# A change to a kernel

A Trainium2 kernel in Tile. Each change is traced through the code before it is run; then its result is given, and at the end why.

## The inputs

From the reference program:

~~~python
D_MODEL = 1024
BATCH = 1
SEQ = 512
DEPTH = 1
CHUNK = 64
Q_BLOCK = 2 * CHUNK
HEAD_DIM = 64
N_FOX_HEADS = 8
N_SB_HEADS = 8
FOX_WIDTH = N_FOX_HEADS * HEAD_DIM
SB_WIDTH = N_SB_HEADS * HEAD_DIM
MIX_WIDTH = FOX_WIDTH + SB_WIDTH
IN_COLS = 3 * FOX_WIDTH + N_FOX_HEADS + 3 * SB_WIDTH
PEER_HEADS = 8
PEER_N_KEYS = 128
PEER_N_EXPERTS = PEER_N_KEYS * PEER_N_KEYS
PEER_TOPK = 16
PEER_D_KEY = 256
PEER_HALF = PEER_D_KEY // 2
PEER_TOKEN_BLOCK = 128
N_MOD = 6
EPS = 1e-6
MIX_WIDTH_2 = D_MODEL
N_HEADS = (MIX_WIDTH_2 // 2) // HEAD_DIM
N_KV_HEADS = 2
ATTN_WIDTH = N_HEADS * HEAD_DIM
KV_WIDTH = N_KV_HEADS * HEAD_DIM
CONV_CH = MIX_WIDTH_2 - ATTN_WIDTH
CONV_GROUPS = CONV_CH // HEAD_DIM
CONV_W = 31
IN_WIDTH = ATTN_WIDTH + 2 * KV_WIDTH + 2 * CONV_CH
Q_BLOCK_2 = 128
GRID_W = 64
ROPE_THETA = 10000.0
ROPE_AXIS_DIM = HEAD_DIM // 2
N_KEYS = 128
N_EXPERTS = N_KEYS * N_KEYS
PEER_DQ = 256
TOKEN_CHUNK = 128
_drawn_inputs = setup_inputs
def setup_inputs(seed=0):
    out = dict(first_inputs(seed))
    for name, value in second_inputs(seed + 1).items():
        if name != "x":
            out[name + "_2"] = value
    return out
def setup_inputs(seed=0):
    import zlib
    import numpy as np
    out = dict(_drawn_inputs(seed))
    spreads = {}
    factors = {'norm1_g_2': 3.218,
     'q_norm_g_2': 8.0,
     'k_norm_g_2': 8.0,
     'conv_b_2': 14.29,
     'conv_ln_g_2': 12.583,
     'conv_ln_b_2': 23.917,
     'norm2_g_2': 9.659,
     'final_g_2': 8.253}
    for name, (base, spread) in spreads.items():
        noise = np.random.default_rng([zlib.crc32(name.encode()), seed]).standard_normal(out[name].shape)
        drawn = base * np.exp(spread * noise) if base else spread * noise
        out[name] = __import__('jax').numpy.asarray(drawn.astype(out[name].dtype))
    for name, factor in factors.items():
        out[name] = (out[name] * factor).astype(out[name].dtype)
    return out
~~~

## The kernel

This version passes the check below. Parts that the changes do not touch are left out, as marked.

~~~python
from contextlib import ExitStack
import concourse.bass as bass
import concourse.tile as tile
from concourse import mybir
from concourse._compat import with_exitstack
from concourse.masks import make_identity
F32 = mybir.dt.float32
F32R = mybir.dt.float32r
BF = mybir.dt.bfloat16
F16 = mybir.dt.float16
I32 = mybir.dt.int32
U32 = mybir.dt.uint32
AF = mybir.ActivationFunctionType
OP = mybir.AluOpType
AX = mybir.AxisListType
PSUM = bass.MemoryType.PSUM
DRAM = bass.MemoryType.DRAM
P = 128
T = 512
NT = T // P
D = 1024
KC = D // P
EPS = 1e-6
BIG = 1e30
def f32(ap):
    return ap.bitcast(F32)
class Split:
    def __init__(self, hi, lo):
        self.hi, self.lo = hi, lo
    def __getitem__(self, k):
        return Split(self.hi[k], self.lo[k])
class Env:
    pass
def mm3(nc, out, a, b, start, stop):
    nc.tensor.matmul(out, a.hi, b.hi, start=start, stop=False)
    nc.tensor.matmul(out, a.hi, b.lo, start=False, stop=False)
    nc.tensor.matmul(out, a.lo, b.hi, start=False, stop=stop)
def split_into(nc, hi, lo, src, eng=None):
    nc.scalar.activation(hi, src, AF.Copy)
    return (eng or nc.vector).tensor_tensor(lo, src, f32(hi), op=OP.subtract)
def stream(e, src, shape, eng=None):
    nc = e.nc
    raw = e.wpool.tile([P, 1024], F32, name="wraw", bufs=e.nraw)
    nc.sync.dma_start(raw, src)
    hi = e.wpool.tile([P, 1024], F32R, name="whi", bufs=e.nsplit)
    lo = e.wpool.tile([P, 1024], F32R, name="wlo", bufs=e.nsplit)
    e.lo_ins = split_into(nc, hi, lo, raw, eng)
    return Split(hi.rearrange("p (a b) -> p a b", a=shape[0]),
                 lo.rearrange("p (a b) -> p a b", a=shape[0]))
def feature_major(e, w_units, u, hT, eng=None):
    w = stream(e, w_units[u], (KC, P), eng)
    ps = e.psum.tile([P, T], F32, name="ps")
    for k in range(KC):
        mm3(e.nc, ps, w[:, k, :], hT[:, k, :], k == 0, k == KC - 1)
    return ps
def token_major(e, w_units, hT, n=512):
    nc = e.nc
    ps = [e.psum.tile([P, T], F32, name="ps") for _ in range(NT)]
    for kk in range(KC // 2):
        w = stream(e, w_units[kk], (2, 512))
        for k in range(2):
            for t in range(NT):
                mm3(nc, ps[t], hT[:, 2 * kk + k, t * P:(t + 1) * P], w[:, k, :],
                    kk == 0 and k == 0, kk == KC // 2 - 1 and k == 1)
    return ps
def inv_rms(e, out, x, scr):
    nc = e.nc
    ss = e.small.tile([P, 1], F32, name="ss")
    nc.scalar.activation(scr, x, AF.Square, accum_out=ss)
    ln = e.small.tile([P, 1], F32, name="lnss")
    nc.scalar.activation(ln, ss, AF.Ln, bias=e.eps, scale=1.0 / D)
    nc.scalar.activation(out, ln, AF.Exp, scale=-0.5)
def transposed_split(e, dst, y, t, gain, shift, back=None):
    nc = e.nc
    for half in range(2):
        ps = e.psum.tile([P, 4, P], F32, name="ps")
        for k in range(4):
            nc.tensor.transpose(ps[:, k, :], y[:, (4 * half + k) * P:(4 * half + k + 1) * P], e.ident)
        tmp = e.w2k().rearrange("p (a b) -> p a b", a=4)
        for k in range(4):
            kk = 4 * half + k
            if shift is None:
                nc.vector.tensor_scalar(tmp[:, k, :], ps[:, k, :], gain[:, kk:kk + 1], None, op0=OP.mult)
            else:
                nc.vector.tensor_scalar(tmp[:, k, :], ps[:, k, :], gain[:, kk:kk + 1],
                                        shift[:, kk:kk + 1], op0=OP.mult, op1=OP.add)
        s = (slice(None), slice(4 * half, 4 * half + 4), slice(t * P, (t + 1) * P))
        split_into(nc, dst.hi[s], dst.lo[s], tmp)
        if back is not None:
            ps = e.psum.tile([P, 4, P], F32, name="ps")
            for k in range(4):
                nc.tensor.transpose(ps[:, k, :], tmp[:, k, :], e.ident)
            nc.scalar.activation(back[:, half * 512:half * 512 + 512], ps.rearrange("p a b -> p (a b)"), AF.Copy)
def ada_block(e, w_ada, j, cact, acc):
    nc = e.nc
    for k in range(KC):
        raw = e.wpool.tile([P, 1024], F32, name="wraw", bufs=e.nraw)
        nc.sync.dma_start(raw, w_ada[k * P:(k + 1) * P, j * 1024:(j + 1) * 1024])
        if k == 0:
            nc.vector.tensor_scalar(acc, raw, cact[:, 0:1], None, op0=OP.mult)
        else:
            nc.vector.scalar_tensor_tensor(acc, raw, cact[:, k:k + 1], acc, op0=OP.mult, op1=OP.add)
def ada_features(e, out, acc, bias, j):
    nc = e.nc
    ps = e.psum.tile([P, T], F32, name="ps")
    for k in range(KC):
        nc.tensor.matmul(ps[:, k:k + 1], acc[:, k * P:(k + 1) * P], e.ones[:, 0:1], start=True, stop=True)
    nc.vector.tensor_tensor(out, ps[:, :KC], bias[:, j * KC:(j + 1) * KC], op=OP.add)
def ada_rows(e, out, acc):
    nc = e.nc
    for half in range(2):
        ps = e.psum.tile([P, T], F32, name="ps")
        s = slice(half * 512, (half + 1) * 512)
        nc.tensor.matmul(ps, e.ones, acc[:, s], start=True, stop=True)
        nc.vector.tensor_tensor(out[:, s], ps, out[:, s], op=OP.add)
def fox_head(e, h, qT, kT, v, fcol, fT, oT):
    nc = e.nc
    nfrow = e.w2k()
    pr = e.psum.tile([P, T], F32, name="ps")
    nc.tensor.matmul(pr, e.nident[:8, h:h + 1].to_broadcast([8, P]), fT, start=True, stop=True)
    nc.scalar.activation(nfrow, pr, AF.Copy)
    c, s = divmod(h, 2)
    r = slice(s * 64, s * 64 + 64)
    pT = [e.w2k() for k in range(NT)]
    for i in range(NT):
        W = (i + 1) * P
        ps = e.psum.tile([P, T], F32, name="ps")
        nc.tensor.matmul(ps[:, :W], qT[r, i * P:(i + 1) * P], kT[r, :W], start=True, stop=True)
        lg = e.w2k()
        nc.vector.scalar_tensor_tensor(lg[:, :W], ps[:, :W], fcol[:, i, h:h + 1], nfrow[:, :W],
                                       op0=OP.add, op1=OP.add)
        nc.gpsimd.affine_select(out=lg[:, i * P:W], in_=lg[:, i * P:W], pattern=[[-1, P]],
                                compare_op=OP.is_ge, fill=-BIG, base=0, channel_multiplier=1)
        mx = e.small.tile([P, 1], F32, name="mx")
        nc.vector.tensor_reduce(mx, lg[:, :W], axis=AX.X, op=OP.max, negate=True)
        l = e.small.tile([P, 1], F32, name="l")
        nc.scalar.activation(lg[:, :W], lg[:, :W], AF.Exp, bias=mx, accum_out=l)
        rl = e.small.tile([P, 1], F32, name="rl")
        nc.vector.reciprocal(rl, l)
        nc.vector.tensor_scalar(lg[:, :W], lg[:, :W], rl, None, op0=OP.mult)
        pt = e.psum.tile([P, T], F32, name="ps")
        for k in range(i + 1):
            nc.tensor.transpose(pt[:, k * P:(k + 1) * P], lg[:, k * P:(k + 1) * P], e.ident)
        for k in range(i + 1):
            if k % 2:
                nc.scalar.activation(pT[k][:, i * P:W], pt[:, k * P:(k + 1) * P], AF.Copy)
            else:
                nc.vector.tensor_copy(pT[k][:, i * P:W], pt[:, k * P:(k + 1) * P])
    for k in range(NT):
        nc.tensor.matmul(oT[r, k * P:], v[:, k, h * 64:(h + 1) * 64], pT[k][:, k * P:],
                         start=k == 0, stop=k == NT - 1, skip_group_check=True)
def sb_head(e, h, qT, kT, v, oT):
    nc = e.nc
    c, s = divmod(h, 2)
    r = slice(s * 64, s * 64 + 64)
    run = None
    for k in range(NT - 1, -1, -1):
        W = T - k * P
        q0 = k * P
        ps = e.psum.tile([P, T], F32, name="ps")
        nc.tensor.matmul(ps[:, :W], kT[r, q0:q0 + P], qT[r, q0:], start=True, stop=True)
        z = e.w2k()
        nc.scalar.activation(z[:, :W], ps[:, :W], AF.Copy)
        sp = e.w2k()
        nc.vector.scalar_tensor_tensor(sp[:, :W], z[:, :W], -1.0, z[:, :W], op0=OP.mult, op1=OP.min)
        nc.scalar.activation(sp[:, :W], sp[:, :W], AF.Exp)
        nc.scalar.activation(sp[:, :W], sp[:, :W], AF.Ln, bias=1.0)
        nc.vector.scalar_tensor_tensor(sp[:, :W], z[:, :W], 0.0, sp[:, :W], op0=OP.max, op1=OP.add)
        nc.gpsimd.affine_select(out=sp[:, :P], in_=sp[:, :P], pattern=[[1, P]],
                                compare_op=OP.is_ge, fill=0.0, base=-1, channel_multiplier=-1)
        pc = e.psum.tile([P, T], F32, name="ps")
        nc.tensor.matmul(pc[:, :W], e.tri, sp[:, :W], start=True, stop=run is None, skip_group_check=True)
        if run is not None:
            nc.tensor.matmul(pc[:, P:W], e.ones, run[:, q0 + P:], start=False, stop=True,
                             skip_group_check=True)
        if k:
            nrun = e.w2k()
            nc.gpsimd.tensor_copy(nrun[:, q0:q0 + P], sp[:, :P])
            if run is not None:
                nc.gpsimd.tensor_tensor(nrun[:, q0 + P:], sp[:, P:W], run[:, q0 + P:], op=OP.add)
            run = nrun
        a = e.w2k()
        nc.vector.tensor_tensor(a[:, :W], z[:, :W], pc[:, :W], op=OP.subtract)
        nc.scalar.activation(a[:, :W], a[:, :W], AF.Exp)
        nc.gpsimd.affine_select(out=a[:, :P], in_=a[:, :P], pattern=[[1, P]],
                                compare_op=OP.is_ge, fill=0.0, base=-1, channel_multiplier=-1)
        yield k, a
def rms_heads(e, mix, chunk, oT, g):
    nc = e.nc
    o = e.w2k()
    nc.vector.tensor_copy(o, oT)
    sq = e.w2k()
    nc.scalar.activation(sq, oT, AF.Square)
    ms = e.psum.tile([P, T], F32, name="ps")
    nc.tensor.matmul(ms, e.blk64, sq, start=True, stop=True)
    nc.scalar.activation(sq, ms, AF.Ln, bias=e.eps)
    nc.scalar.activation(sq, sq, AF.Exp, scale=-0.5)
    m = e.w2k()
    nc.vector.scalar_tensor_tensor(m, o, g, sq, op0=OP.mult, op1=OP.mult)
    split_into(nc, mix.hi[:, chunk, :], mix.lo[:, chunk, :], m)
def consts(e, ctx):
    nc = e.nc
    c = e.cpool
    e.ident = c.tile([P, P], F32, name="ident")
    make_identity(nc, e.ident)
    e.ones = c.tile([P, P], F32, name="ones")
    nc.vector.memset(e.ones, 1.0)
    e.iota4 = c.tile([P, P, 4], F16, name="iota4")
    nc.gpsimd.iota(e.iota4, pattern=[[1, P], [0, 4]], base=0, channel_multiplier=0,
                   allow_small_or_imprecise_dtypes=True)
    e.iota16 = c.tile([P, TOPK], BF, name="iota16")
    nc.gpsimd.iota(e.iota16, pattern=[[1, TOPK]], base=0, channel_multiplier=0, allow_small_or_imprecise_dtypes=True)
    e.eps = c.tile([P, 1], F32, name="eps")
    nc.vector.memset(e.eps, EPS)
    e.tri = c.tile([P, P], F32, name="tri")
    nc.gpsimd.affine_select(out=e.tri, in_=e.ones, pattern=[[-1, P]], compare_op=OP.is_ge, fill=0.0,
                            base=0, channel_multiplier=1)
    e.blk64 = c.tile([P, P], F32, name="blk64")
    nc.vector.memset(e.blk64, 0.0)
    nc.vector.memset(e.blk64[0:64, 0:64], 1.0 / 64)
    nc.vector.memset(e.blk64[64:128, 64:128], 1.0 / 64)
    e.nident = c.tile([P, P], F32, name="nident")
    nc.vector.tensor_scalar(e.nident, e.ident, -1.0, None, op0=OP.mult)
def mixer1(e, a, dbg):
    nc = e.nc
    with ExitStack() as st:
        e.work = st.enter_context(e.tc.tile_pool(name="m1work", bufs=2))
        e.w2k = lambda: e.work.tile([P, T], F32, name="w2k", bufs=11)
        mp = st.enter_context(e.tc.tile_pool(name="m1", bufs=1))
        cT = mp.tile([P, KC], F32, name="cT")
        nc.scalar.dma_start(cT, a["c"])
        bada = mp.tile([P, 6 * KC], F32, name="bada")
        nc.scalar.dma_start(bada, a["b_ada_f"])
        gmix = mp.tile([P, KC], F32, name="gmix")
        nc.scalar.dma_start(gmix, a["g_norm_mix"])
        gffn = mp.tile([P, KC], F32, name="gffn")
        nc.scalar.dma_start(gffn, a["g_norm_ffn"])
        gfox = mp.tile([P, 1], F32, name="gfox")
        gsb = mp.tile([P, 1], F32, name="gsb")
        for s in range(2):
            nc.scalar.dma_start(gfox[s * 64:(s + 1) * 64], a["g_out_fox"])
            nc.scalar.dma_start(gsb[s * 64:(s + 1) * 64], a["g_out_sb"])
        bf = mp.tile([8, 1], F32, name="bf")
        nc.scalar.dma_start(bf, a["b_forget"])
        gt1 = mp.tile([P, D], F32, name="gt1")
        for j, g in ((0, gt1), (1, e.gt2)):
            nc.scalar.dma_start(g, a["b_ada_g"][j:j + 1, :].to_broadcast([P, D]))
        wf = mp.tile([P, KC, 8], F32, name="wf")
        nc.scalar.dma_start(wf, a["w_f"])
        for t in range(NT):
            nc.gpsimd.dma_start(e.X[:, t, :], a["x"][t * P:(t + 1) * P, :])
        cact = mp.tile([P, KC], F32, name="cact")
        nc.scalar.activation(cact, cT, AF.Exp, scale=-1.0)
        nc.vector.tensor_scalar(cact, cact, 1.0, None, op0=OP.add)
        nc.vector.reciprocal(cact, cact)
        nc.vector.tensor_tensor(cact, cact, cT, op=OP.mult)
        acc = mp.tile([P, 2, D], F32, name="acc")
        sh1 = mp.tile([P, KC], F32, name="sh1")
        ga1 = mp.tile([P, KC], F32, name="ga1")
        for j, o in ((0, sh1), (1, ga1)):
            ada_block(e, a["w_ada"], j, cact, acc[:, j])
            ada_features(e, o, acc[:, j], bada, j)
        nc.vector.scalar_tensor_tensor(ga1, ga1, 1.0, gmix, op0=OP.add, op1=OP.mult)
        inv = mp.tile([P, NT], F32, name="inv")
        for t in range(NT):
            y = e.work.tile([P, D], F32, name="y")
            inv_rms(e, inv[:, t:t + 1], e.X[:, t, :], y)
            nc.scalar.activation(y, e.X[:, t, :], AF.Copy, scale=inv[:, t:t + 1])
            transposed_split(e, e.hT, y, t, ga1, sh1)
        hf = e.hT
        psf = e.psum.tile([P, T], F32, name="ps")
        wfr = mp.tile([P, 2, KC, 8], F32R, name="wfr")
        split_into(nc, wfr[:, 0], wfr[:, 1], wf)
        for k in range(KC):
            mm3(nc, psf[:8], Split(wfr[:, 0, k], wfr[:, 1, k]), hf[:, k, :], k == 0, k == KC - 1)
        fl = mp.tile([8, T], F32, name="fl")
        nc.vector.tensor_scalar(fl, psf[:8], bf, None, op0=OP.add)
        ls = mp.tile([8, T], F32, name="ls")
# ... lines 279 to 282 left out
        fT = mp.tile([8, T], F32, name="fT")
        nc.vector.tensor_tensor_scan(fT, ls, ls, 0.0, op0=OP.add, op1=OP.bypass)
        psc = e.psum.tile([P, NT, 8], F32, name="ps")
        for t in range(NT):
            nc.tensor.transpose(psc[:, t, :], fT[:, t * P:(t + 1) * P], e.ident[:8, :8])
        fcol = mp.tile([P, NT, 8], F32, name="fcol")
        nc.vector.tensor_copy(fcol, psc)
        v = [mp.tile([P, NT, 512], F32, name=f"v{i}") for i in range(2)]
        mix = Split(mp.tile([P, KC, T], F32R, name="mixhi"), mp.tile([P, KC, T], F32R, name="mixlo"))
        for i in range(2):
            for t, ps in enumerate(token_major(e, a["w_v"][i], e.hT)):
                nc.scalar.activation(v[i][:, t, :], ps, AF.Copy)
        for c in range(4):
            qT, kT = {}, {}
            for i in range(2):
                ps = feature_major(e, a["w_qk"], (2 * i) * 4 + c, e.hT)
                qT[i] = e.work.tile([P, T], F32, name=f"qT{i}", bufs=2)
                nc.scalar.activation(qT[i], ps, AF.Copy, scale=0.125)
                ps = feature_major(e, a["w_qk"], (2 * i + 1) * 4 + c, e.hT)
                kT[i] = e.work.tile([P, T], F32, name=f"kT{i}", bufs=2)
                nc.vector.tensor_copy(kT[i], ps)
            oT = e.psum.tile([P, T], F32, name="ps")
            for s in range(2):
                fox_head(e, 2 * c + s, qT[0], kT[0], v[0], fcol, fT, oT)
            rms_heads(e, mix, c, oT, gfox)
            oT = e.psum.tile([P, T], F32, name="ps")
            for s in range(2):
                h = 2 * c + s
                parts = dict(sb_head(e, h, qT[1], kT[1], v[1], oT))
                for k in range(NT):
                    nc.tensor.matmul(oT[s * 64:(s + 1) * 64, k * P:], v[1][:, k, h * 64:(h + 1) * 64],
                                     parts[k][:, :T - k * P], start=k == 0, stop=k == NT - 1,
                                     skip_group_check=True)
            rms_heads(e, mix, 4 + c, oT, gsb)
        sh2 = mp.tile([P, KC], F32, name="sh2")
        ga2 = mp.tile([P, KC], F32, name="ga2")
        ada_block(e, a["w_ada"], 2, cact, acc[:, 0])
        ada_rows(e, gt1, acc[:, 0])
        for j, o in ((3, sh2), (4, ga2)):
            ada_block(e, a["w_ada"], j, cact, acc[:, j % 2])
            ada_features(e, o, acc[:, j % 2], bada, j)
        nc.vector.scalar_tensor_tensor(ga2, ga2, 1.0, gffn, op0=OP.add, op1=OP.mult)
        ada_block(e, a["w_ada"], 5, cact, acc[:, 1])
        ada_rows(e, e.gt2, acc[:, 1])
        for half in range(2):
            s = slice(half * 512, half * 512 + 512)
            for t, ps in enumerate(token_major(e, a["w_out"][half], mix)):
                tmp = e.w2k()
                nc.vector.tensor_tensor(tmp, ps, gt1[:, s], op=OP.mult)
                nc.vector.tensor_tensor(e.X[:, t, s], e.X[:, t, s], tmp, op=OP.add)
        for t in range(NT):
            y = e.work.tile([P, D], F32, name="y")
            inv_rms(e, inv[:, t:t + 1], e.X[:, t, :], y)
            nc.scalar.activation(y, e.X[:, t, :], AF.Copy, scale=inv[:, t:t + 1])
            transposed_split(e, e.hT, y, t, ga2, sh2, e.hrow if t == NT - 1 else None)
            nc.sync.dma_start(e.Xd[t], e.X[:, t, :])
        dbg("fcol", fcol)
        dbg("v1", v[1])
        dbg("mix", mix)
def rms_rows(e, out, x, grow, scr, inv):
    inv_rms(e, inv, x, scr)
    e.nc.vector.scalar_tensor_tensor(out, x, inv, grow, op0=OP.mult, op1=OP.mult)
def sigmoid(e, out, x, nbias=0.0):
    nc = e.nc
    nc.scalar.activation(out, x, AF.Exp, bias=nbias, scale=-1.0)
    nc.vector.tensor_scalar(out, out, 1.0, None, op0=OP.add)
    nc.vector.reciprocal(out, out)
def norm_rope(e, out, ps, nh, g, cs, t):
    nc = e.nc
    x = ps.rearrange("p (h d) -> p h d", d=64)
    n = nh * 64
    sq = e.w2k()[:, :n].rearrange("p (h d) -> p h d", d=64)
    nc.scalar.activation(sq, x, AF.Square)
    ss = e.small.tile([P, 8], F32, name="ss8")[:, :nh]
    nc.vector.tensor_reduce(ss, sq, axis=AX.X, op=OP.add)
    nc.scalar.activation(ss, ss, AF.Ln, bias=e.eps, scale=1.0 / 64)
    nc.scalar.activation(ss, ss, AF.Exp, scale=-0.5)
    y = e.w2k()[:, :n].rearrange("p (h d) -> p h d", d=64)
    nc.vector.tensor_tensor(y, x, ss[:, :, None].to_broadcast([P, nh, 64]), op=OP.mult)
    nc.vector.tensor_tensor(y, y, g[:, None, :].to_broadcast([P, nh, 64]), op=OP.mult)
    y5 = y.rearrange("p h (a s f) -> p h a s f", a=2, s=2)
    s5 = sq.rearrange("p h (a s f) -> p h a s f", a=2, s=2)
    sn = cs[:, t, 1, :].rearrange("p (a s f) -> p a s f", a=2, s=2)
    for s in range(2):
        nc.vector.tensor_tensor(s5[:, :, :, s, :], y5[:, :, :, 1 - s, :],
                                sn[:, None, :, s, :].to_broadcast([P, nh, 2, 16]), op=OP.mult)
    nc.vector.tensor_tensor(y, y, cs[:, t, 0, None, :].to_broadcast([P, nh, 64]), op=OP.mult)
    nc.vector.tensor_tensor(out, y, sq, op=OP.add)
def gqa_head(e, h, qT, kT, v, oT):
    nc = e.nc
    s, kv = h % 2, h // 4
    r = slice(s * 64, s * 64 + 64)
    pT = e.work.tile([P, NT, T], F32, name="pT", bufs=2)
    for i in range(NT):
        ps = e.psum.tile([P, T], F32, name="ps")
        nc.tensor.matmul(ps, qT[r, h // 2, i * P:(i + 1) * P], kT[r, kv, :], start=True, stop=True)
        mx = e.small.tile([P, 1], F32, name="mx")
        nc.vector.tensor_reduce(mx, ps, axis=AX.X, op=OP.max, negate=True)
        l = e.small.tile([P, 1], F32, name="l")
        pr = e.w2k()
        nc.scalar.activation(pr, ps, AF.Exp, bias=mx, accum_out=l)
        rl = e.small.tile([P, 1], F32, name="rl")
        nc.vector.reciprocal(rl, l)
        nc.vector.tensor_scalar(pr, pr, rl, None, op0=OP.mult)
        pt = e.psum.tile([P, NT, P], F32, name="ps")
# ... lines 388 to 392 left out
def mixer2(e, a, dbg):
    nc = e.nc
    CP = T + 30
    with ExitStack() as st:
        e.work = st.enter_context(e.tc.tile_pool(name="m2work", bufs=2))
        e.w2k = lambda: e.work.tile([P, T], F32, name="w2k", bufs=12)
        mp = st.enter_context(e.tc.tile_pool(name="m2", bufs=1))
        def load(name, shape, src=None):
            t = mp.tile(shape, F32, name=name)
            nc.gpsimd.dma_start(t, a[name] if src is None else src)
            return t
        gfin = e.work.tile([P, D], F32, name="y")
# ... lines 405 to 415 left out
        nlb = mp.tile([P, 4], F32, name="nlb")
        nc.vector.tensor_scalar(nlb, lb, -1.0, None, op0=OP.mult)
        o512 = mp.tile([P, P], F32, name="o512")
        nc.vector.memset(o512, 1.0 / 512)
        inv = mp.tile([P, NT], F32, name="inv")
        for t in range(NT):
            y = e.work.tile([P, D], F32, name="y")
            rms_rows(e, e.X[:, t, :], e.X[:, t, :], gfin, y, inv[:, t:t + 1])
            y = e.work.tile([P, D], F32, name="y")
# ... lines 425 to 427 left out
        qT = mp.tile([P, 4, T], F32, name="qT")
        kT = mp.tile([P, 2, T], F32, name="kT")
        v = mp.tile([P, NT, P], F32, name="v")
        mix = Split(mp.tile([P, KC, T], F32R, name="mixhi"), mp.tile([P, KC, T], F32R, name="mixlo"))
        for t, ps in enumerate(token_major(e, a["w_q2"], e.hT)):
# ... lines 433 to 435 left out
            pt = e.psum.tile([P, 4, P], F32, name="ps")
# ... lines 437 to 439 left out
        pkv = [e.psum.tile([P, T], F32, name="ps") for _ in range(NT)]
# ... lines 441 to 446 left out
        for t, ps in enumerate(pkv):
# ... lines 448 to 453 left out
            pt = e.psum.tile([P, 2, P], F32, name="ps")
# ... lines 455 to 457 left out
        cv = mp.tile([P, 4, T], F32, name="cv")
        for c in range(4):
# ... lines 460 to 463 left out
            hc = e.work.tile([P, CP], F32, name="hc", bufs=2)
# ... lines 465 to 471 left out
        for c in range(4):
            oT = e.psum.tile([P, T], F32, name="ps")
# ... lines 474 to 478 left out
        pm = e.psum.tile([P, T], F32, name="ps")
        for c in range(4):
            nc.tensor.matmul(pm, o512, cv[:, c, :], start=c == 0, stop=c == 3)
        pv = e.psum.tile([P, T], F32, name="ps")
# ... lines 483 to 489 left out
        nc.scalar.activation(rs, rs, AF.Exp, scale=-0.5)
# ... lines 491 to 497 left out
        for half in range(2):
# ... lines 499 to 501 left out
        for t in range(NT):
            y = e.work.tile([P, D], F32, name="y")
# ... lines 504 to 508 left out
NL = 16
TOPK = 16
NB = 128
ND = 3
TD = ND * P
LAG = 34
GG = 8
GC = 16
GS = 8192.0
def top16(nc, val, idx, x):
    nc.vector.max(val[:, 0:8], x)
    nc.vector.max_index(idx[:, 0:8], val[:, 0:8], x)
    nc.vector.match_replace(x, val[:, 0:8], x, -BIG)
    nc.vector.max(val[:, 8:16], x)
    nc.vector.max_index(idx[:, 8:16], val[:, 8:16], x)
def choose_head(e, pool, val, top, pos, h):
    nc = e.nc
    v1, v2 = val[:, :, 2 * h, :], val[:, :, 2 * h + 1, :]
    cand = pool.tile([P, NT, 64], F32, name="t2k", bufs=6)
    for a0, a1, n, at in ((0, 1, 16, 0), (1, 4, 8, 16), (4, 8, 4, 40), (8, 16, 1, 56)):
        s = [P, NT, a1 - a0, n]
        nc.vector.tensor_tensor(cand[:, :, at:at + (a1 - a0) * n].rearrange("p t (a b) -> p t a b", b=n),
                                v1[:, :, a0:a1, None].to_broadcast(s), v2[:, :, None, 0:n].to_broadcast(s), op=OP.add)
    for t in range(NT):
        top16(nc, top[:, t, h, :], pos[:, t, h, :], cand[:, t, :])
def decode(e, pool, pos, ab):
    nc = e.nc
    s = [P, NT, 8, TOPK]
    pf = [pool.tile(s, F32, name="t2k", bufs=6) for i in range(3)]
    nc.vector.tensor_copy(pf[0], pos)
    sh = pool.tile(s, U32, name="t2k", bufs=6)
# ... lines 540 to 546 left out
    st = pool.tile(s, F32, name="t2k", bufs=6)
    nc.vector.tensor_scalar(st, pf[1], 8.0, 8.0, op0=OP.mult, op1=OP.add)
    nc.vector.scalar_tensor_tensor(st, pf[1], 16.0, st, op0=OP.mult, op1=OP.min)
    nc.vector.scalar_tensor_tensor(st, pf[1], 48.0, st, op0=OP.add, op1=OP.min)
    nc.vector.tensor_scalar(pf[1], pf[1], 4.0, 24.0, op0=OP.mult, op1=OP.add)
    nc.vector.tensor_tensor(st, st, pf[1], op=OP.min)
    nc.vector.tensor_tensor(ab[:, 1], pf[0], st, op=OP.subtract)
def lookup(e, pool, ab, idf, t, J):
    nc = e.nc
    s = [P, 8, TOPK, TOPK]
    for i in range(2):
        sel = pool.tile(s, BF, name="t4k", bufs=6)
        nc.scalar.activation(sel, ab[:, i, t, :, :, None].to_broadcast(s), AF.Copy)
        oh = pool.tile(s, BF, name="t4k", bufs=6)
# ... lines 561 to 570 left out
def softmax16(e, pool, top, gate):
    nc = e.nc
    s = [P, NT, 8, TOPK]
    nc.vector.tensor_tensor(gate, top, top[:, :, :, 0:1].to_broadcast(s), op=OP.subtract)
    nc.scalar.activation(gate, gate, AF.Exp)
    sm = pool.tile([P, NT, 8], F32, name="sm", bufs=1)
    nc.vector.tensor_reduce(sm, gate, axis=AX.X, op=OP.add)
    nc.vector.reciprocal(sm, sm)
    g2 = pool.tile(s, F32, name="t2k", bufs=6)
    nc.vector.tensor_tensor(g2, gate, sm[:, :, :, None].to_broadcast(s), op=OP.mult)
    return g2
def spread(e, pool, J, gate, t, Gd):
    nc = e.nc
    ps = e.psum.tile([P, 4, P], F32, name="ps")
    for i in range(3):
        nc.tensor.transpose(ps[:, i, :], gate[:, t].rearrange("p h k -> p (h k)") if i == 2 else J[:, i, :], e.ident)
    JT = pool.tile([P, 4, P], F16, name="JT")
    gs = pool.tile([P, P], F32, name="gs")
# ... lines 589 to 594 left out
    for c in range(P // GC):
        stage = pool.tile([P, NB // GG, GG, GC], F32, name="t8k", bufs=2)
        for q in range(GC // 4):
            k = c * GC + 4 * q
            oh = pool.tile([P, 4, P, 4], F16, name="t4k", bufs=6)
            def col(i):
                return JT[:, i, None, k:k + 4].to_broadcast(s)
# ... lines 602 to 605 left out
            ps = e.psum.tile([P, 4, P], F32, name="ps")
# ... lines 607 to 614 left out
def gathered(e, pool, idx, gate, u_rows, v_rows, hrow, gelu, acc):
    nc = e.nc
    act = pool.tile([P, P], F32, name="gact", bufs=1)
    for j in range(P):
        row = pool.tile([P, D], F32, name="row", bufs=e.nrow)
# ... lines 620 to 625 left out
    for j in range(P):
        row = pool.tile([P, D], F32, name="row", bufs=e.nrow)
# ... lines 628 to 634 left out
def run_for(gen, cost):
    while cost > 0:
        c = next(gen, None)
        if c is None:
            return False
        cost -= c
    return True
def peer(e, wq, keys_d, lists, u_blocks, u_rows, v_rows, hT, hrow, gelu, finish):
    nc, tc = e.nc, e.tc
    Gd = e.dram.tile([NB // GG, P, TD // GC, GG, GC], F32, name="Gd")
    with ExitStack() as st:
        pool = st.enter_context(tc.tile_pool(name="peer", bufs=2))
        e.junk = pool.tile([P, D], BF, name="junk", bufs=1)
        acc3 = pool.tile([P, D], F32, name="acc3", bufs=1)
        eidx = pool.tile([P, P], I32, name="eidx", bufs=1)
        gate3 = pool.tile([P, P], F32, name="gate3", bufs=1)
        acts = {}
        def down(b):
            w = stream(e, u_blocks[b], (KC, P), nc.gpsimd if b < LAG else nc.vector)
            ps = e.psum.tile([P, T], F32, name="ps")
            for k in range(KC):
                mm3(nc, ps[:, :TD], w[:, k, :], hT[:, k, :TD], k == 0, k == KC - 1)
            acts[b] = pool.tile([P, TD], F32, name="act", bufs=LAG + 2)
            nc.scalar.activation(acts[b], ps[:, :TD], gelu)
        def routing(rp):
            nk = max(lists) + 1
            keys = rp.tile([P, nk, P], F32, name="t8k", bufs=2)
            nc.scalar.dma_start(keys, keys_d)
            val = rp.tile([P, NT, NL, TOPK], F32, name="t4k", bufs=6)
            idx = rp.tile([P, NT, NL, TOPK], U32, name="t4k", bufs=6)
            top = rp.tile([P, NT, 8, TOPK], F32, name="top", bufs=1)
            pos = rp.tile([P, NT, 8, TOPK], U32, name="pos", bufs=1)
            for l in range(NL):
                ps = feature_major(e, wq, l, hT, nc.gpsimd)
                qT = rp.tile([P, T], F32, name="t2k", bufs=6)
                nc.scalar.activation(qT, ps, AF.Copy)
                ps = e.psum.tile([P, NT, P], F32, name="ps")
                for t in range(NT):
                    nc.tensor.matmul(ps[:, t, :], qT[:, t * P:(t + 1) * P], keys[:, lists[l], :], start=True, stop=True)
                sc = rp.tile([P, NT, P], F32, name="t2k", bufs=6)
# ... lines 675 to 679 left out
            idf = rp.tile([P, NT, NL, TOPK], BF, name="idf", bufs=1)
            nc.vector.tensor_copy(idf, idx)
            ab = rp.tile([P, 2, NT, 8, TOPK], BF, name="ab", bufs=1)
            decode(e, rp, pos, ab)
            ex = rp.tile([P, NT, 8, TOPK], F32, name="ex", bufs=1)
            gate = softmax16(e, rp, top, ex)
            yield 0
            for t in range(NT):
                J = rp.tile([P, 2, P], F32, name="J")
# ... lines 689 to 693 left out
        with tc.tile_pool(name="route", bufs=2) as rp:
# ... lines 695 to 700 left out
        dp = st.enter_context(tc.tile_pool(name="dense", bufs=2))
        bg = gathered(e, dp, eidx, gate3, u_rows, v_rows, hrow, gelu, acc3)
        acc = [e.psum.tile([P, T], F32, name="ps") for _ in range(2 * ND)]
        gts = []
        def load_gates(gt, g, q):
            n = TD // GC // 4
            nc.sync.dma_start(gt[:, q * n:(q + 1) * n].rearrange("p c i t -> p (c i t)"),
                              Gd[g, :, q * n:(q + 1) * n].rearrange("p c i t -> p (c i t)"))
        gts.append(dp.tile([P, TD // GC, GG, GC], F32, name="gt"))
# ... lines 710 to 712 left out
        for b in range(NB):
            if b % GG == 0:
                gt = gts.pop(0)
                if b + GG < NB:
                    gts.append(dp.tile([P, TD // GC, GG, GC], F32, name="gt"))
            if gts and b % 2 == 0:
                load_gates(gts[-1], b // GG + 1, b % GG // 2)
            a = dp.tile([P, TD], F32, name="a")
            nc.vector.tensor_tensor(a.rearrange("p (c t) -> p c t", t=GC),
                                    acts.pop(b).rearrange("p (c t) -> p c t", t=GC), gt[:, :, b % GG, :], op=OP.mult)
            A = Split(dp.tile([P, TD], F32R, name="ahi"), dp.tile([P, TD], F32R, name="alo"))
            split_into(nc, A.hi, A.lo, a)
            V = stream(e, v_rows[b * P:(b + 1) * P, :], (2, 512), nc.gpsimd)
# ... lines 726 to 739 left out
def tile_two_blocks(ctx, tc, a, dbg=lambda *k: None, stop=None):
# ... lines 741 to 743 left out
    e.nraw, e.nsplit = 4, 2
    e.cpool = ctx.enter_context(tc.tile_pool(name="cpool", bufs=1))
    e.small = ctx.enter_context(tc.tile_pool(name="small", bufs=8))
    e.keep = ctx.enter_context(tc.tile_pool(name="keep", bufs=1))
    e.wpool = ctx.enter_context(tc.tile_pool(name="wpool", bufs=2))
    e.dram = ctx.enter_context(tc.tile_pool(name="dram", bufs=1, space=DRAM))
    e.nrow = 6
    e.hT = Split(e.keep.tile([P, KC, T], F32R, name="hThi"), e.keep.tile([P, KC, T], F32R, name="hTlo"))
    e.hrow = e.keep.tile([P, D], F32, name="hrow")
    e.gt2 = e.keep.tile([P, D], F32, name="gt2")
    e.Xd = e.dram.tile([NT, P, D], F32, name="Xd")
    nc.scalar.preload_act_table_set("natural_log_exp_and_others")
    consts(e, ctx)
    def add_x(pool, acc, acc3, store, gain):
        for t in range(NT):
            x = pool.tile([P, D], F32, name="row", bufs=e.nrow)
            nc.sync.dma_start(x, e.Xd[t])
            y = pool.tile([P, D], F32, name="row", bufs=e.nrow)
            for half in range(2):
                s = slice(half * 512, half * 512 + 512)
                src = acc3[:, s] if t == ND else acc[2 * t + half]
                if gain is not None:
                    nc.vector.tensor_tensor(y[:, s], src, gain[:, s], op=OP.mult)
                    src = y[:, s]
                nc.vector.tensor_tensor(y[:, s], src, x[:, s], op=OP.add)
            store(t, y, x)
    def mid(pool, acc, acc3):
        add_x(pool, acc, acc3, lambda t, y, scr: nc.sync.dma_start(e.Xd2[t], y), e.gt2)
    def end(pool, acc, acc3):
        gf = e.gt2
        nc.gpsimd.dma_start(gf, a["final_g"].to_broadcast([P, D]))
        def store(t, y, scr):
            inv = e.small.tile([P, 1], F32, name="inv")
            rms_rows(e, y, y, gf, scr, inv)
            nc.sync.dma_start(a["out"][t * P:(t + 1) * P, :], y)
        add_x(pool, acc, acc3, store, None)
    with tc.tile_pool(name="psum", bufs=8, space=PSUM) as e.psum:
        e.Xd2 = e.dram.tile([NT, P, D], F32, name="Xd2")
        with tc.tile_pool(name="X1", bufs=1) as xp:
            e.X = xp.tile([P, NT, D], F32, name="X")
            mixer1(e, a, dbg)
        dbg("x1", e.Xd)
        peer(e, a["w_query"], a["sub_keys"], list(range(NL)), a["expert_down"], a["expert_down_rows"], a["expert_up"],
             e.hT, e.hrow, AF.Gelu, mid)
        dbg("x2", e.Xd2)
        nc.scalar.preload_act_table_set("natural_log_exp_and_others")
        with tc.tile_pool(name="X2", bufs=1) as xp:
            e.X = xp.tile([P, NT, D], F32, name="X")
            for t in range(NT):
                nc.sync.dma_start(e.X[:, t, :], e.Xd2[t])
            mixer2(e, a, dbg)
        dbg("x3", e.Xd)
        peer(e, a["wq2"], a["keys2"], [0, 1] * 8, a["u2"], a["u2_rows"], a["v2"], e.hT, e.hrow, AF.Gelu_apprx_tanh, end)
def layout(i):
    import numpy as np
    def feat(w):
        k, n = w.shape
        return w.reshape(KC, P, n // P, P).transpose(2, 1, 0, 3).reshape(n // P, P, KC * P)
    def tok(w):
        k, n = w.shape
        return w.reshape(4, 2, P, n // 512, 512).transpose(3, 0, 2, 1, 4).reshape(n // 512, 4, P, 1024)
    def cols(g):
        return g.reshape(-1, P).T
    def g(n):
        return np.asarray(i[n])
    w_in = g("w_in")[0]
    b = g("b_ada")[0]
    o = {
        "x": g("x")[0], "c": cols(g("c")[0]), "w_ada": g("w_ada")[0],
        "b_ada_f": cols(b), "b_ada_g": np.stack([b[2048:3072], b[5120:6144]]),
        "g_norm_mix": cols(g("g_norm_mix")[0]), "g_norm_ffn": cols(g("g_norm_ffn")[0]),
# ... lines 815 to 844 left out
def kernel(**inputs):
# ... lines 846 to 850 left out
    for name, v in layout(inputs).items():
        arrays[f"in_{name}_dram"] = v
        args[name] = nc.dram_tensor(f"in_{name}_dram", v.shape, mybir.dt.from_np(v.dtype), kind="ExternalInput").ap()
    args["out"] = nc.dram_tensor("out_0_dram", (T, D), F32, kind="ExternalOutput").ap()
# ... lines 855 to 859 left out
~~~

## The check

Each version is built for the chip and then run in the instruction-level simulator with its race detector on. The run must end, and the outputs must be finite and agree with the reference within bounds. A version can fail by a data race, a semaphore race, a deadlock, NaN or inf, wrong values, a read of memory that it has not written, or a refusal by the build. The simulator fills memory that was never written with NaN and refuses most reads of bytes that still belong to an earlier tile. Tile gives a tile its slot at its first write; tiles of one tag take their slots in the order in which the code first writes them, while other ready work may be reordered; a deadlock over slots is found when the kernel is built.

## Change 1, to the kernel above

~~~diff
--- before.py
+++ after.py
@@ -91,15 +91,17 @@
             for k in range(4):
                 nc.tensor.transpose(ps[:, k, :], tmp[:, k, :], e.ident)
             nc.scalar.activation(back[:, half * 512:half * 512 + 512], ps.rearrange("p a b -> p (a b)"), AF.Copy)
+def ada_step(e, w_ada, j, k, cact, acc):
+    nc = e.nc
+    raw = e.wpool.tile([P, 1024], F32, name="wraw", bufs=e.nraw)
+    nc.sync.dma_start(raw, w_ada[k * P:(k + 1) * P, j * 1024:(j + 1) * 1024])
+    if k == 0:
+        nc.vector.tensor_scalar(acc, raw, cact[:, 0:1], None, op0=OP.mult)
+    else:
+        nc.vector.scalar_tensor_tensor(acc, raw, cact[:, k:k + 1], acc, op0=OP.mult, op1=OP.add)
 def ada_block(e, w_ada, j, cact, acc):
-    nc = e.nc
     for k in range(KC):
-        raw = e.wpool.tile([P, 1024], F32, name="wraw", bufs=e.nraw)
-        nc.sync.dma_start(raw, w_ada[k * P:(k + 1) * P, j * 1024:(j + 1) * 1024])
-        if k == 0:
-            nc.vector.tensor_scalar(acc, raw, cact[:, 0:1], None, op0=OP.mult)
-        else:
-            nc.vector.scalar_tensor_tensor(acc, raw, cact[:, k:k + 1], acc, op0=OP.mult, op1=OP.add)
+        ada_step(e, w_ada, j, k, cact, acc)
 def ada_features(e, out, acc, bias, j):
     nc = e.nc
     ps = e.psum.tile([P, T], F32, name="ps")
@@ -113,19 +115,17 @@
         s = slice(half * 512, (half + 1) * 512)
         nc.tensor.matmul(ps, e.ones, acc[:, s], start=True, stop=True)
         nc.vector.tensor_tensor(out[:, s], ps, out[:, s], op=OP.add)
-def fox_head(e, h, qT, kT, v, fcol, fT, oT):
+def fox_head(e, h, qz, kT, v, fcol, fT, pT):
     nc = e.nc
     nfrow = e.w2k()
     pr = e.psum.tile([P, T], F32, name="ps")
     nc.tensor.matmul(pr, e.nident[:8, h:h + 1].to_broadcast([8, P]), fT, start=True, stop=True)
     nc.scalar.activation(nfrow, pr, AF.Copy)
-    c, s = divmod(h, 2)
-    r = slice(s * 64, s * 64 + 64)
-    pT = [e.w2k() for k in range(NT)]
+    pT.extend(e.w2k() for k in range(NT))
     for i in range(NT):
         W = (i + 1) * P
         ps = e.psum.tile([P, T], F32, name="ps")
-        nc.tensor.matmul(ps[:, :W], qT[r, i * P:(i + 1) * P], kT[r, :W], start=True, stop=True)
+        nc.tensor.matmul(ps[:, :W], qz[:, i * P:W], kT[:, :W], start=True, stop=True)
         lg = e.w2k()
         nc.vector.scalar_tensor_tensor(lg[:, :W], ps[:, :W], fcol[:, i, h:h + 1], nfrow[:, :W],
                                        op0=OP.add, op1=OP.add)
@@ -146,19 +146,15 @@
                 nc.scalar.activation(pT[k][:, i * P:W], pt[:, k * P:(k + 1) * P], AF.Copy)
             else:
                 nc.vector.tensor_copy(pT[k][:, i * P:W], pt[:, k * P:(k + 1) * P])
-    for k in range(NT):
-        nc.tensor.matmul(oT[r, k * P:], v[:, k, h * 64:(h + 1) * 64], pT[k][:, k * P:],
-                         start=k == 0, stop=k == NT - 1, skip_group_check=True)
-def sb_head(e, h, qT, kT, v, oT):
-    nc = e.nc
-    c, s = divmod(h, 2)
-    r = slice(s * 64, s * 64 + 64)
+        yield
+def sb_head(e, h, qz, kT, v, parts):
+    nc = e.nc
     run = None
     for k in range(NT - 1, -1, -1):
         W = T - k * P
         q0 = k * P
         ps = e.psum.tile([P, T], F32, name="ps")
-        nc.tensor.matmul(ps[:, :W], kT[r, q0:q0 + P], qT[r, q0:], start=True, stop=True)
+        nc.tensor.matmul(ps[:, :W], kT[:, q0:q0 + P], qz[:, q0:], start=True, stop=True)
         z = e.w2k()
         nc.scalar.activation(z[:, :W], ps[:, :W], AF.Copy)
         sp = e.w2k()
@@ -179,12 +175,13 @@
             if run is not None:
                 nc.gpsimd.tensor_tensor(nrun[:, q0 + P:], sp[:, P:W], run[:, q0 + P:], op=OP.add)
             run = nrun
-        a = e.w2k()
+        a = z
         nc.vector.tensor_tensor(a[:, :W], z[:, :W], pc[:, :W], op=OP.subtract)
         nc.scalar.activation(a[:, :W], a[:, :W], AF.Exp)
         nc.gpsimd.affine_select(out=a[:, :P], in_=a[:, :P], pattern=[[1, P]],
                                 compare_op=OP.is_ge, fill=0.0, base=-1, channel_multiplier=-1)
-        yield k, a
+        parts[k] = a
+        yield
 def rms_heads(e, mix, chunk, oT, g):
     nc = e.nc
     o = e.w2k()
@@ -195,9 +192,7 @@
     nc.tensor.matmul(ms, e.blk64, sq, start=True, stop=True)
     nc.scalar.activation(sq, ms, AF.Ln, bias=e.eps)
     nc.scalar.activation(sq, sq, AF.Exp, scale=-0.5)
-    m = e.w2k()
-    nc.vector.scalar_tensor_tensor(m, o, g, sq, op0=OP.mult, op1=OP.mult)
-    split_into(nc, mix.hi[:, chunk, :], mix.lo[:, chunk, :], m)
+    nc.vector.scalar_tensor_tensor(mix[:, chunk, :], o, g, sq, op0=OP.mult, op1=OP.mult)
 def consts(e, ctx):
     nc = e.nc
     c = e.cpool
@@ -224,8 +219,8 @@
 def mixer1(e, a, dbg):
     nc = e.nc
     with ExitStack() as st:
-        e.work = st.enter_context(e.tc.tile_pool(name="m1work", bufs=2))
-        e.w2k = lambda: e.work.tile([P, T], F32, name="w2k", bufs=11)
+        e.work = st.enter_context(e.tc.tile_pool(name="m1work", bufs=3))
+        e.w2k = lambda: e.work.tile([P, T], F32, name="w2k", bufs=15)
         mp = st.enter_context(e.tc.tile_pool(name="m1", bufs=1))
         cT = mp.tile([P, KC], F32, name="cT")
         nc.scalar.dma_start(cT, a["c"])
@@ -254,12 +249,12 @@
         nc.vector.tensor_scalar(cact, cact, 1.0, None, op0=OP.add)
         nc.vector.reciprocal(cact, cact)
         nc.vector.tensor_tensor(cact, cact, cT, op=OP.mult)
-        acc = mp.tile([P, 2, D], F32, name="acc")
         sh1 = mp.tile([P, KC], F32, name="sh1")
         ga1 = mp.tile([P, KC], F32, name="ga1")
         for j, o in ((0, sh1), (1, ga1)):
-            ada_block(e, a["w_ada"], j, cact, acc[:, j])
-            ada_features(e, o, acc[:, j], bada, j)
+            acc = e.work.tile([P, D], F32, name="y")
+            ada_block(e, a["w_ada"], j, cact, acc)
+            ada_features(e, o, acc, bada, j)
         nc.vector.scalar_tensor_tensor(ga1, ga1, 1.0, gmix, op0=OP.add, op1=OP.mult)
         inv = mp.tile([P, NT], F32, name="inv")
         for t in range(NT):
@@ -288,45 +283,69 @@
         fcol = mp.tile([P, NT, 8], F32, name="fcol")
         nc.vector.tensor_copy(fcol, psc)
         v = [mp.tile([P, NT, 512], F32, name=f"v{i}") for i in range(2)]
-        mix = Split(mp.tile([P, KC, T], F32R, name="mixhi"), mp.tile([P, KC, T], F32R, name="mixlo"))
+        mix = mp.tile([P, KC, T], F32, name="mix")
+        qz = [[[mp.tile([P, T], F32, name=f"qz{b}{i}{s}") for s in range(2)] for i in range(2)] for b in range(2)]
+        for b in range(2):
+            for i in range(2):
+                for s in range(2):
+                    nc.gpsimd.memset(qz[b][i][s], 0.0)
         for i in range(2):
             for t, ps in enumerate(token_major(e, a["w_v"][i], e.hT)):
                 nc.scalar.activation(v[i][:, t, :], ps, AF.Copy)
-        for c in range(4):
-            qT, kT = {}, {}
+        def ada_late():
+            for j in (2, 3, 4, 5):
+                acc = e.work.tile([P, D], F32, name="y")
+                for k in range(KC):
+                    ada_step(e, a["w_ada"], j, k, cact, acc)
+                    yield
+                if j == 2:
+                    ada_rows(e, gt1, acc)
+                elif j == 5:
+                    ada_rows(e, e.gt2, acc)
+                else:
+                    ada_features(e, sh2 if j == 3 else ga2, acc, bada, j)
+            nc.vector.scalar_tensor_tensor(ga2, ga2, 1.0, gffn, op0=OP.add, op1=OP.mult)
+        sh2 = mp.tile([P, KC], F32, name="sh2")
+        ga2 = mp.tile([P, KC], F32, name="ga2")
+        ada = ada_late()
+        def project(c):
+            kT = {}
             for i in range(2):
                 ps = feature_major(e, a["w_qk"], (2 * i) * 4 + c, e.hT)
-                qT[i] = e.work.tile([P, T], F32, name=f"qT{i}", bufs=2)
-                nc.scalar.activation(qT[i], ps, AF.Copy, scale=0.125)
+                for s in range(2):
+                    rows = slice(s * 64, s * 64 + 64)
+                    nc.scalar.activation(qz[c % 2][i][s][rows], ps[rows], AF.Copy, scale=0.125)
                 ps = feature_major(e, a["w_qk"], (2 * i + 1) * 4 + c, e.hT)
                 kT[i] = e.work.tile([P, T], F32, name=f"kT{i}", bufs=2)
                 nc.vector.tensor_copy(kT[i], ps)
-            oT = e.psum.tile([P, T], F32, name="ps")
-            for s in range(2):
-                fox_head(e, 2 * c + s, qT[0], kT[0], v[0], fcol, fT, oT)
-            rms_heads(e, mix, c, oT, gfox)
-            oT = e.psum.tile([P, T], F32, name="ps")
-            for s in range(2):
-                h = 2 * c + s
-                parts = dict(sb_head(e, h, qT[1], kT[1], v[1], oT))
+            return kT
+        for c in range(4):
+            kT = project(c)
+            pT = [[], []]
+            parts = [{}, {}]
+            gens = [f for s in range(2) for f in (fox_head(e, 2 * c + s, qz[c % 2][0][s], kT[0], v[0], fcol, fT, pT[s]),
+                                                  sb_head(e, 2 * c + s, qz[c % 2][1][s], kT[1], v[1], parts[s]))]
+            for _ in range(NT + 1):
+                for g in gens:
+                    next(g, None)
+                for _ in range(2):
+                    next(ada, None)
+            for i, g in ((0, gfox), (1, gsb)):
+                oT = e.psum.tile([P, T], F32, name="ps")
                 for k in range(NT):
-                    nc.tensor.matmul(oT[s * 64:(s + 1) * 64, k * P:], v[1][:, k, h * 64:(h + 1) * 64],
-                                     parts[k][:, :T - k * P], start=k == 0, stop=k == NT - 1,
-                                     skip_group_check=True)
-            rms_heads(e, mix, 4 + c, oT, gsb)
-        sh2 = mp.tile([P, KC], F32, name="sh2")
-        ga2 = mp.tile([P, KC], F32, name="ga2")
-        ada_block(e, a["w_ada"], 2, cact, acc[:, 0])
-        ada_rows(e, gt1, acc[:, 0])
-        for j, o in ((3, sh2), (4, ga2)):
-            ada_block(e, a["w_ada"], j, cact, acc[:, j % 2])
-            ada_features(e, o, acc[:, j % 2], bada, j)
-        nc.vector.scalar_tensor_tensor(ga2, ga2, 1.0, gffn, op0=OP.add, op1=OP.mult)
-        ada_block(e, a["w_ada"], 5, cact, acc[:, 1])
-        ada_rows(e, e.gt2, acc[:, 1])
+                    for s in range(2):
+                        h = 2 * c + s
+                        w = pT[s][k][:, k * P:] if i == 0 else parts[s][k][:, :T - k * P]
+                        nc.tensor.matmul(oT[s * 64:(s + 1) * 64, k * P:], v[i][:, k, h * 64:(h + 1) * 64], w,
+                                         start=k == 0, stop=k == NT - 1, skip_group_check=True)
+                rms_heads(e, mix, 4 * i + c, oT, g)
+        for _ in ada:
+            pass
+        for c in (0, 4, 1, 5, 2, 6, 3, 7):
+            split_into(nc, e.hT.hi[:, c, :], e.hT.lo[:, c, :], mix[:, c, :])
         for half in range(2):
             s = slice(half * 512, half * 512 + 512)
-            for t, ps in enumerate(token_major(e, a["w_out"][half], mix)):
+            for t, ps in enumerate(token_major(e, a["w_out"][half], e.hT)):
                 tmp = e.w2k()
                 nc.vector.tensor_tensor(tmp, ps, gt1[:, s], op=OP.mult)
                 nc.vector.tensor_tensor(e.X[:, t, s], e.X[:, t, s], tmp, op=OP.add)
@@ -336,9 +355,6 @@
             nc.scalar.activation(y, e.X[:, t, :], AF.Copy, scale=inv[:, t:t + 1])
             transposed_split(e, e.hT, y, t, ga2, sh2, e.hrow if t == NT - 1 else None)
             nc.sync.dma_start(e.Xd[t], e.X[:, t, :])
-        dbg("fcol", fcol)
-        dbg("v1", v[1])
-        dbg("mix", mix)
 def rms_rows(e, out, x, grow, scr, inv):
     inv_rms(e, inv, x, scr)
     e.nc.vector.scalar_tensor_tensor(out, x, inv, grow, op0=OP.mult, op1=OP.mult)
~~~

### Trace

1. The diff in order.
 - `ada_step` is split out of `ada_block`: tag `wraw`, Sync load, VectorE multiply-add into `acc`.
 - `fox_head` takes zero-padded `qz`, contracts over all 128 partitions, fills a caller's list `pT` with four `w2k` tiles, yields once per `i`, and no longer writes `oT`.
 - `sb_head` does the same with `qz`, sets `a = z`, stores `parts[k] = a`, yields once per `k`.
 - `rms_heads` writes float32 `mix[:, chunk, :]` directly.
 - Pool `m1work`: default bufs 2 to 3 (tag `y`), `w2k` 11 to 15.
 - `acc` moves from pool `m1` to tag `y`.
 - `mix` becomes one F32 tile; eight `qz` tiles [128, 512] are added, zeroed on GpSimd.
 - `ada_late` is a generator; `project(c)` writes the halves of `qz`; four generators are advanced in rounds; the `oT` matmuls follow all rounds.
 - `mix` is split into `e.hT`, which `token_major` then reads. Three `dbg` calls go.

2. `ada_step`: same instructions, same order. `acc` is first written whole at `k == 0` by `tensor_scalar(acc, raw, cact[:, 0:1], ...)`. All six `j` values go through `k == 0` first, so no unwritten read.

3. `qz` values. Are the unused halves defined? `nc.gpsimd.memset(qz[b][i][s], 0.0)` covers 128 partitions, and `project` writes only `rows` (0..63 for s=0, 64..127 for s=1) from `ps[rows]`. The other half stays 0 for every `c`, since `qz[c % 2][i][s]` always takes the same rows. The 128-row contraction therefore adds 64 zero products to the head's own 64. `kT` is fully written by `tensor_copy(kT[i], ps)`. Operands are F32 on both sides, start partition 0 or 64. Values hold.

4. SBUF space in mixer1, per partition, as a difference from the passing version: `w2k` +4x2048 = +8192; `y` +4096; `qT0`, `qT1` -4x2048 = -8192; `acc` -8192; `mix` -16384; `qz` +8x2048 = +16384. Net -4096 bytes. The pool is smaller than before, so space does not stop the build here.

5. `a = z`: `tensor_tensor(a, z, pc)` is elementwise onto the same access pattern. Earlier readers of `z` (two `scalar_tensor_tensor` for `sp`) precede it and are ordered by Tile. What changes is lifetime: the `z` tile now lives as the part, until the `oT` matmuls.

6. Lifetimes in tag `w2k`, 15 slots. The `oT` matmuls are the last readers of every `pT` and `parts` tile. They stand after the loop `for _ in range(NT + 1)`, and their weights cover both heads. Final demand: `pT` 2x4 = 8, `parts` 2x4 = 8, so 16 tiles for 15 slots, before `sp`, `lg`, `nfrow` or `run` are counted. Could some be released early? This needs the first-write order, so the rounds are run by hand for c = 0.

7. Slots are taken at first write. `pT[k]` is first written in trip `i == k`, so `pT.extend(...)` itself takes nothing. Generator order in a round: fox s=0, sb s=0, fox s=1, sb s=1.
 - Round 1 (fox i=0, sb k=3). Each fox leaves `nfrow` and `pT[0]`; its `lg` dies after the transposes. Each sb leaves `z` and `nrun`; `sp` dies. End: nfrow 2, pT 2, parts 2, run 2 = 8.
 - Round 2 (i=1, k=2). Each fox adds one `pT`, each sb one `z`, and its new `nrun` replaces the old one after the GpSimd add reads it. End: nfrow 2, pT 4, parts 4, run 2 = 12. The peak in sb s=1 is 11 on entry (8 after round 1, +2 from head 0, +1 `pT` from fox 1), then z, sp, nrun = 14, which fits.
 - Round 3 (i=2, k=1). Entry 12. Fox s=0: `lg` makes 13, `pT[0][2]` may make 14, then `lg` is released: 13. Sb s=0: `z` = 14, `sp` = 15. Next `nrun = e.w2k()` under `if k:` with k=1, first written by `nc.gpsimd.tensor_copy(nrun[:, q0:q0 + P], sp[:, :P])`: a 16th.

8. Can any of those 15 be freed before `nrun` has its slot?
 - `nfrow` x2: fox trips i=2 of s=1 and i=3 of both still read them, and those trips write `lg`, a later tile of the same tag.
 - `pT`: 3 of s=0, 2 of s=1. Later trips write further columns into each (`pT[k][:, i * P:W]`), from a later `lg`, and then the `oT` matmuls read them.
 - `parts`: 3 of sb 0, with the current `z`, and 2 of sb 1. Read by `oT` matmuls only, after every round.
 - Old `run` of sb 0: read by `nc.gpsimd.tensor_tensor(nrun[:, q0 + P:], sp[:, P:W], run[:, q0 + P:], ...)`, which writes the very tile that is waiting.
 - `run` of sb 1: read in its own trip k=1, after a later `z` and `sp`.
 - `sp`: also read by that add into `nrun`.
 Sum: 2 + 5 + 5 + 2 + 1 = 15, all pinned.

9. Could reordering rescue it? `w2k` tiles are first written in code order, so no later `lg` or `z` can pass `nrun`. The `oT` tile is of tag `ps`, whose later first writes also queue behind it: `oT` comes after the `pc` of sb head 1 at k=0, which needs an `sp` not yet placed. Even a matmul free of that order would have to wait for round 4: a fox `oT` matmul lacks `pT` columns for queries 384..511, and the first sb `oT` matmul, which the others into its tile follow, lacks `parts[s][0]`. No earlier `c` exists to hand slots back; this is the first trip. The `y` tiles used by `ada_late` are another tag. The lines left out of mixer1 stand before this loop and cannot add slots.

10. Remaining places. `ada_late` reads `sh2`, `ga2`, assigned before the first `next`. Splitting `mix` into `e.hT` comes after the last `project`, and Tile orders the write behind the `feature_major` reads. `rms_heads` chunk `4 * i + c` covers 0..7 once. The group of each head in `oT` sits in its own quadrants, so interleaving s=0 and s=1 with `start=k == 0` does not clear the other's bits: the Trainium skill's PSUM page makes the zero region the bank times the 32-partition quadrants written. None of these produces a failure.

11. Weighing. Values, PSUM groups and space hold. The tag `w2k` runs out at c=0, round 3, sb head 0, k=1, where `nrun` needs a 16th slot while 15 tiles are held by readers that come only after it. This holds on every schedule and is met when the kernel is scheduled, before any run. The forecast is a deadlock over slots.

Verdict before the run: it deadlocks (chance of passing: 3 in 100).

### Result

The version deadlocked.

~~~text
DeadlockException: Deadlock detected!
Tile whi_1251 (needed by I-1253, InstActivation from kernel.py::39) is waiting for a slot of tag 'whi' (without tag= or offset=, a tile's tag is its name) of pool 'wpool' (bufs=2); all of that tag's slots are held by whi_1185, whi_1218.
Tile wraw_1776 (needed by I-1777, InstDMACopy from kernel.py::44) is waiting for a slot of tag 'wraw' (without tag= or offset=, a tile's tag is its name) of pool 'wpool' (bufs=4); all of that tag's slots are held by wraw_1249, wraw_1282, wraw_1710, wraw_1743.
Tile w2k_998 (needed by I-1000, InstTensorTensor from kernel.py::176) is waiting for a slot of tag 'w2k' (without tag= or offset=, a tile's tag is its name) of pool 'm1work' (bufs=15); all of that tag's slots are held by w2k_791, w2k_795, w2k_796, w2k_797, w2k_818, w2k_833, w2k_837, w2k_838, w2k_860, w2k_903, w2k_914, w2k_941, w2k_952, w2k_987, w2k_989.
If the tiles on a line above must be live at the same time, raise bufs= for their tag or give some of them another tag.
  line 871, in kernel: with _tile.TileContext(nc) as tc:
~~~

## Trying a fix

Steps 7 and 8 found it: `w2k_998` is the `nrun` of kernel.py::176, and the 15 tiles held are those step 8 sums. The `whi` and `wraw` waits belong to later work. Recounting onward, the full round needs 18 slots, so the repair must supply slots within the space.

~~~diff
--- before.py
+++ after.py
@@ -156,5 +156,5 @@
         ps = e.psum.tile([P, T], F32, name="ps")
         nc.tensor.matmul(ps[:, :W], kT[:, q0:q0 + P], qz[:, q0:], start=True, stop=True)
-        z = e.w2k()
+        z = e.work.tile([P, W], F32, name=f"z{k}", bufs=2)
         nc.scalar.activation(z[:, :W], ps[:, :W], AF.Copy)
         sp = e.w2k()
@@ -221,5 +221,5 @@
     with ExitStack() as st:
         e.work = st.enter_context(e.tc.tile_pool(name="m1work", bufs=3))
-        e.w2k = lambda: e.work.tile([P, T], F32, name="w2k", bufs=15)
+        e.w2k = lambda: e.work.tile([P, T], F32, name="w2k", bufs=12)
         mp = st.enter_context(e.tc.tile_pool(name="m1", bufs=1))
         cT = mp.tile([P, KC], F32, name="cT")
~~~

Each `z{k}` tag holds one part per head, so 2 slots suffice. In `w2k` the peak is head 1, k=1: 2 `nfrow`, 6 `pT`, 2 runs, `sp` and `nrun`, exactly 12. The new tags take 10240 bytes and `w2k` loses 6144; that spends the 4096 bytes the change had saved, so the total equals the passing version's. The risk is a miscount at 12, or a value fault hidden by the deadlock. Chance of passing: 88 in 100.

The patched version passed the check.

The run confirms that the patched version builds, with 12 slots for `w2k` and two for each `z{k}`, that the space suffices and that the values agree; it was not run on a chip. The patch cures the fault and keeps the interleaving. It gives up slack: a `z{k}` of the next `c` waits for the `oT` matmuls that read the same head's part. That 12 is the least count, and the peak of 18, were not tested.

## Why change 1 failed

The deciding rule comes from the check: a slot is taken at first write, in code order within a tag, so a tile that waits for a later reader cannot give way to the tile that this reader needs. Before the change each head ran its own `oT` matmuls before the next head began, so `w2k` never had to hold the `pT` or `parts` tiles of more than one head at a time.

On a chip. The build stops while the instructions are being ordered, so no program exists and nothing reaches a chip.

The trace in hindsight. The forecast was right. Steps 7 and 8 decided it: they name the tile that waits and count all 15 holders. The -4096 bytes of step 4 and the 16 final tiles of step 6 recount correctly; the peak on the way to those 16 is higher, at 18. The message names the add of line 176 as the instruction that needs the slot, where step 7 names the copy; both write the same tile. In step 4 it is the two pools together that are smaller: `m1work` alone grew by 4096 bytes and `m1` shrank by 8192. Step 8's "Read by `oT` matmuls only" leaves out the subtract, the exponential and the `affine_select` that still have to run on the current `z`; that tile stays held all the same. Step 3's "start partition 0 or 64" is loose for the score matmuls: `qz[:, i * P:W]` and `kT[:, :W]` start at partition 0; only the accesses through `rows` start at 0 or 64. None of this changes the argument. The failing version's own result left its values untested; the patched version, which keeps the padded queries, `a = z` and the late matmuls, passed. Step 9 only places the lines left out of `mixer1` before the loop.

To carry over. When sequential heads become interleaved generators whose outputs are consumed after all rounds, walk the shared tag's first writes in code order and count, at each one, the tiles whose last reader comes later, including the operands of the instruction that needs the new slot. Carry the count past the first stop, to the peak, before choosing a number of slots.
